# A change to a kernel

A Trainium2 kernel in Tile for eight cores. Each change is traced through the code before it is run; then its result is given, and at the end why.

## The inputs

From the reference program:

~~~python
D_MODEL = 1024
BATCH = 1
SEQ = 256
DEPTH = 2
ATT_GROUPS = ((128, 1), (512, 4), (2048, 16))
HEADS_PER_GROUP = 4
N_ATT_HEADS = HEADS_PER_GROUP * len(ATT_GROUPS)
ATT_HEAD_DIM = 64
ATT_WIDTH = N_ATT_HEADS * ATT_HEAD_DIM
ATT_OUT_WIDTH = HEADS_PER_GROUP * ATT_HEAD_DIM
BLOCK = 128
ALIBI_MAX = 8.0
NEG_INF = -1e30
RET_HEADS = 8
RET_KEY_DIM = 64
RET_VAL_DIM = 128
RET_QK_WIDTH = RET_HEADS * RET_KEY_DIM
RET_V_WIDTH = RET_HEADS * RET_VAL_DIM
RET_CHUNK = 128
ROPE_BASE = 10000.0
D_FF = 2816
N_EXPERTS = 8
TOP_K = 2
EPS = 1e-6
IN_SIZES = (ATT_WIDTH, ATT_WIDTH, ATT_WIDTH, RET_QK_WIDTH, RET_QK_WIDTH, RET_V_WIDTH, RET_V_WIDTH, D_MODEL, D_MODEL)
IN_COLS = sum(IN_SIZES)
IN_SPLIT_POINTS = tuple(int(v) for v in np.cumsum(IN_SIZES)[:-1])
kernel_name = 'hybrid_dilated_retention_moe_block'
_drawn_inputs = setup_float32
def setup_float32(seed: int = 0) -> dict:
    key = jax.random.key(0)
    ks = jax.random.split(key, 24)
    n_dense = (DEPTH + 1) // 2
    n_moe = DEPTH // 2
    f32 = jnp.float32
    def w(k, shape, fan_in):
        return jax.random.normal(k, shape, f32) * (fan_in ** -0.5)
    def gain(k, shape):
        return 1.0 + 0.05 * jax.random.normal(k, shape, f32)
    def bias(k, shape, scale):
        return scale * jax.random.normal(k, shape, f32)
    D = D_MODEL
    return {
        'x': jax.random.normal(ks[0], (BATCH, SEQ, D), f32),
        'c': jax.random.normal(ks[1], (BATCH, D), f32),
        'w_ada': w(ks[2], (DEPTH, D, 6 * D), D),
        'b_ada': bias(ks[3], (DEPTH, 6 * D), 0.02),
        'norm_pre_mix': gain(ks[4], (DEPTH, D)),
        'w_in': w(ks[5], (DEPTH, D, IN_COLS), D),
        'w_att_proj': w(ks[6], (DEPTH, ATT_OUT_WIDTH, D), ATT_OUT_WIDTH),
        'w_ret_proj': w(ks[7], (DEPTH, RET_V_WIDTH, D), RET_V_WIDTH),
        'w_mix_out': w(ks[8], (DEPTH, D, D), D),
        'norm_post_mix': gain(ks[9], (DEPTH, D)),
        'norm_pre_ffn': gain(ks[10], (DEPTH, D)),
        'w_ffn_gate': w(ks[11], (n_dense, D, D_FF), D),
        'w_ffn_up': w(ks[12], (n_dense, D, D_FF), D),
        'w_ffn_down': w(ks[13], (n_dense, D_FF, D), D_FF),
        'w_router': w(ks[14], (n_moe, D, N_EXPERTS), D),
        'b_router': bias(ks[15], (n_moe, N_EXPERTS), 0.01),
        'w_exp_gate': w(ks[16], (n_moe, N_EXPERTS, D, D_FF), D),
        'w_exp_up': w(ks[17], (n_moe, N_EXPERTS, D, D_FF), D),
        'w_exp_down': w(ks[18], (n_moe, N_EXPERTS, D_FF, D), D_FF),
        'norm_post_ffn': gain(ks[19], (DEPTH, D)),
    }
def setup_float32(seed=0):
    import zlib
    import numpy as np
    out = dict(_drawn_inputs(seed))
    spreads = {}
    factors = {'b_router': 8.0}
    for name, (base, spread) in spreads.items():
        noise = np.random.default_rng([zlib.crc32(name.encode()), seed]).standard_normal(out[name].shape)
        drawn = base * np.exp(spread * noise) if base else spread * noise
        out[name] = __import__('jax').numpy.asarray(drawn.astype(out[name].dtype))
    for name, factor in factors.items():
        out[name] = (out[name] * factor).astype(out[name].dtype)
    return out
def setup_inputs():
    return {k: jnp.asarray(v).astype(jnp.bfloat16) for k, v in setup_float32(0).items()}
~~~

## The kernel

This version passes the check below. Parts that the changes do not touch are left out, as marked.

~~~python
import numpy as np
import concourse.bass as bass
from concourse import dve_ops, mybir
BF = mybir.dt.bfloat16
HF = mybir.dt.float16
I32 = mybir.dt.int32
U32 = mybir.dt.uint32
F32 = mybir.dt.float32
A = mybir.ActivationFunctionType
O = mybir.AluOpType
AX = mybir.AxisListType.X
MESH = ("core_a", "core_b", "hbm")
GROUPS = [list(range(8))]
P = 128
EPS = 1e-6
WINDOW = 4
def input_shard_spec():
    return {
        "x": (None, None, MESH),
        "c": (None, MESH),
        "w_ada": (None, MESH, None),
        "norm_pre_mix": (None, MESH),
# ... lines 23 to 43 left out
    lg = np.log1p(-np.exp2(-5.0 - np.arange(8)))
# ... lines 45 to 47 left out
    core = np.zeros((8, 128, 256 + 768 + 2), np.float64)
# ... lines 49 to 60 left out
def kernel(tc, ins, outs):
# ... lines 62 to 68 left out
    iota_d = nc.inline_tensor(np.tile(np.arange(512, dtype=np.float16), (128, 1)), name="iota_tab")
    pid = nc.sync.partition_id()
    with (
        tc.sbuf_pool(name="const", bufs=1) as cp,
        tc.sbuf_pool(name="wts", bufs=6) as wp,
        tc.sbuf_pool(name="gp", bufs=2) as gpp,
        tc.sbuf_pool(name="comm", bufs=1) as cm,
        tc.sbuf_pool(name="work", bufs=2) as wk,
        tc.psum_pool(name="ps", bufs=7) as pp,
        tc.psum_pool(name="pw", bufs=1) as pwp,
    ):
        def psum(shape, dt=F32, name="ps"):
            return pp.tile(shape, dt, name=name, tag="ps")
        issued = []
        paced = mybir.DependencyInfo(mybir.DependencyClass.Sync, mybir.DependencyReason.SCHED_ONLY)
        def dma(out, in_, window=WINDOW):
            i = nc.sync.dma_start(out=out, in_=in_)
            if len(issued) >= window:
                tc.add_manual_dep(i.ins, issued[-window].ins.name, paced, reason="bound the load queue")
            issued.append(i)
            return i
        adma = nc.scalar.dma_start
        c_bf = cp.tile([P, 1], BF, name="c_bf")
        dma(out=c_bf[:], in_=ins["c"][:, :].rearrange("a (p o) -> (a p) o", o=1))
        xn = cp.tile([P, 2, P], BF, name="xn")
        dma(out=xn[:], in_=ins["x"][0, :, :].rearrange("(t p) d -> p t d", p=P))
        ada0 = wp.tile([P, 6144], BF, name="ada0", tag="W")
        for a in (0, 1024):
            dma(out=ada0[:, a : a + 1024], in_=ins["w_ada"][0, :, a : a + 1024])
        sv = cp.tile([20, P], BF, name="sv")
        tc.keep_in_program_order(nc.scalar.preload_act_table_set("exp_and_others"))
        pida = nc.scalar.partition_id()
        idf = cp.tile([P, P], F32, name="idf")
        adma(out=idf[:], in_=id_d[:, :])
        adma(out=sv[0:12, :], in_=ins["b_ada"].rearrange("l (v s p) -> s (l v) p", v=6, s=8)[bass.ds(pida, 1), :, :].rearrange("s a p -> (s a) p"))
        adma(out=sv[12:14, :], in_=ins["norm_pre_mix"][:, :])
        cf = cp.tile([P, 4], F32, name="cf")
        tc.keep_in_program_order(nc.scalar.activation(cf[:, 0:1], c_bf[:], A.Tanh, scale=0.5))
        tc.keep_in_program_order(nc.scalar.preload_act_table_set("natural_log_exp_and_others"))
        for i, n in enumerate(("norm_pre_mix", "norm_post_mix", "norm_pre_ffn", "norm_post_ffn")):
            if i:
                nc.gpsimd.dma_start(out=sv[12 + 2 * i : 14 + 2 * i, :], in_=ins[n][:, :])
        iota = cp.tile([P, 512], HF, name="iota")
        rope = cp.tile([P, 2, 256], F32, name="rope")
        core = cp.tile([P, 1026], F32, name="core")
        def load_w_in(l):
            w = wp.tile([P, 8, 960], BF, name=f"w_in{l}", tag="W")
            gt = gpp.tile([P, 6144], BF, name=f"gp{l}", tag="gp")
            wg = gt[:, 0:2048].rearrange("p (k c) -> p k c", k=8)
            src = ins["w_in"][l].rearrange("(k p) c -> p k c", p=P)
            def ld(dst0, n, base, step):
                off = nc.sync.snap(base + step * pid) if step else base
                dma(out=w[:, :, dst0 : dst0 + n], in_=src[:, :, bass.ds(off, n)])
            def ldj(dst0, base):
                off = nc.sync.snap(base + 64 * (pid // 2))
                dma(out=w[:, :, dst0 : dst0 + 64], in_=src[:, :, bass.ds(off, 64)])
            def ldk(dst, n, base, step):
                off = nc.sync.snap(base + step * pid)
                for k in (0, 4):
                    dma(out=dst[:, k : k + 4, :], in_=src[:, k : k + 4, bass.ds(off, n)])
            ld(0, 64, 2304, 64)
            ld(64, 64, 2816, 64)
            if l == 0:
                dma(out=rope[:], in_=rope_d[:, :, :])
            ldk(w[:, :, 256:384], 128, 3328, 128)
            ldj(384, 1536)
            ldj(448, 1792)
            ldj(512, 2048)
            ldj(576, 0)
            ldj(640, 256)
            if l == 0:
                cdst = core_d.rearrange("a p c -> (a p) c")[bass.ds(nc.sync.snap(pid * 128), 128), :]
                dma(out=core[:, 0:256], in_=cdst[:, 0:256])
                dma(out=core[:, 1024:1026], in_=cdst[:, 1024:1026])
            ldj(704, 768)
            ldj(768, 1024)
            ldj(832, 512)
            ldj(896, 1280)
            if l == 0:
                dma(out=core[:, 256:640], in_=cdst[:, 256:640])
                dma(out=core[:, 640:1024], in_=cdst[:, 640:1024])
            ldk(w[:, :, 128:256], 128, 4352, 128)
            if l == 0:
                for a in range(2048, 6144, 1024):
                    dma(out=ada0[:, a : a + 1024], in_=ins["w_ada"][0, :, a : a + 1024])
            for dst0, base in ((128, 6400), (0, 5376)):
                ldk(wg[:, :, dst0 : dst0 + 128], 128, base, 128)
            return w, wg, gt
        def load_proj(l, gt):
            wa = gt[0:64, 2048:2560].rearrange("p (j c) -> p j c", j=4)
            wr = gt[:, 2560:3584].rearrange("p (k c) -> p k c", k=8)
            wm = gt[:, 3584:4736].rearrange("p (k c) -> p k c", k=8)
            dma(out=wa, in_=ins["w_att_proj"][l].rearrange("(j p) c -> p j c", p=64))
            for dst, n in ((wr, "w_ret_proj"), (wm, "w_mix_out")):
                for k in (0, 4):
                    dma(out=dst[:, k : k + 4, 0:P], in_=ins[n][l, k * P : (k + 4) * P, :].rearrange("(k p) c -> p k c", p=P))
            return wa, wr, wm
        def load_ffn(gate, up, down, name, w=None):
            window = WINDOW if w is None else 6
            if w is None:
                w = wp.tile([P, 8704], BF, name=name, tag="W")
            g = w[:, 0:2816].rearrange("p (k c) -> p k c", k=8)
            u = w[:, 2816:5632].rearrange("p (k c) -> p k c", k=8)
            d = w[:, 5632:8704].rearrange("p (k c) -> p k c", k=3)
            for dst, srcw in ((g, gate), (u, up)):
                for k0, k1 in ((0, 3), (3, 6), (6, 8)):
                    dma(out=dst[:, k0:k1, :], in_=srcw[k0 * P : k1 * P, :].rearrange("(k p) c -> p k c", p=P), window=window)
            for k in range(2):
                dma(out=d[:, k, :], in_=down[k * P : (k + 1) * P, :], window=window)
            dma(out=d[0:96, 2, :], in_=down[256:352, :], window=window)
            return g, u, d, w
        w_in = [load_w_in(0)]
        adma(out=iota[:], in_=iota_d[:, :])
        proj = [load_proj(0, w_in[0][2])]
        ffn0 = load_ffn(ins["w_ffn_gate"][0], ins["w_ffn_up"][0], ins["w_ffn_down"][0], "ffn0")
        ada1 = wp.tile([P, 6144], BF, name="ada1", tag="W")
        for a in range(0, 6144, 1024):
            dma(out=ada1[:, a : a + 1024], in_=ins["w_ada"][1, :, a : a + 1024])
        w_in.append(load_w_in(1))
        proj.append(load_proj(1, w_in[1][2]))
        wrt = cp.tile([P, 8], BF, name="wrt")
        dma(out=wrt[:], in_=ins["w_router"][0, :, :])
        br = cp.tile([1, 8], BF, name="br")
        dma(out=br[:], in_=ins["b_router"][:, :])
        tri = cp.tile([P, P], BF, name="tri")
        nc.gpsimd.dma_start(out=tri[:], in_=tri_d[:, :])
        experts = []
        for e in range(8):
            if e < 6:
                experts.append(load_ffn(ins["w_exp_gate"][0, e], ins["w_exp_up"][0, e], ins["w_exp_down"][0, e], f"exp{e}"))
        def late_expert(e):
            experts.append(load_ffn(ins["w_exp_gate"][0, e], ins["w_exp_up"][0, e], ins["w_exp_down"][0, e], f"exp{e}", experts[e - 6][3]))
        idb = cp.tile([P, P], BF, name="idb")
        nc.vector.tensor_copy(idb[:], idf[:])
        idh = cp.tile([P, P], HF, name="idh")
        nc.vector.tensor_copy(idh[:], idf[:])
        ones_m = cp.tile([P, P], BF, name="ones_m")
        nc.vector.memset(ones_m[:], 1.0)
        ones_v = cp.tile([P, P], BF, name="ones_v")
        nc.vector.memset(ones_v[:], 1.0 / 128)
        eps_t = cp.tile([P, 1], F32, name="eps_t")
        nc.vector.memset(eps_t[:], EPS)
        eps4_t = cp.tile([P, 1], F32, name="eps4_t")
        nc.vector.memset(eps4_t[:], 4 * EPS)
        hs = cm.tile([P, 8, 768], BF, name="hs")
        hsf = hs[:].rearrange("p a b -> p (a b)").bitcast(HF)
        big = hsf[:, 0:2048].rearrange("p (r c) -> p r c", r=8)
        retd = hsf[:, 2048:4096].rearrange("p (r c) -> p r c", r=8)
        mrgd = hsf[:, 4096:6144].rearrange("p (r c) -> p r c", r=8)
        hsf3 = hsf.rearrange("p (r c) -> p r c", r=8)
        red = cm.tile([P, 8, 512], BF, name="red")
        redd = red[:].rearrange("p a b -> p (a b)").bitcast(HF)[:, 0:2048].rearrange("p (r c) -> p r c", r=8)
        find = red[:].rearrange("p a b -> p (a b)")[:, 0:2048].rearrange("p (t r d) -> p t r d", t=2, r=8)
        sd = cm.tile([P, 8, 24], F32, name="sd")
        e1d = cm.tile([P, 8, 24], F32, name="e1d")
        attd = red[0:64].rearrange("p a b -> p (a b)").bitcast(HF)[:, 2048:3072].rearrange("p (r c) -> p r c", r=8)
        modA = cm.tile([P, 8, 2], F32, name="modA")
        modB = cm.tile([P, 8, 4], F32, name="modB")
        modC = cm.tile([P, 8, 6], F32, name="modC")
        shared = [t[:] for t in (hs, red, sd, e1d, modA, modB, modC)]
        with tc.collective(replica_groups=GROUPS, shared_outs=shared, sems=36) as cc:
            nsem = [0]
            def xchg(dst, src, **kw):
                s = cc.sems[nsem[0]]
                nsem[0] += 1
                inc = cc.remote_dma_broadcast_einops(dst, src, remote_sem=s, **kw)
                cc.wait_inc(s, inc, acquire=[dst])
            hot = pwp.tile([P, 512], F32, name="hot")
            def warm(n, after=None):
                for i in range(n):
                    src = iota[:]
                    if i == 0 and after is not None:
                        src = after
                    m = nc.tensor.matmul(hot[:, 0 : src.free_size()], idb[:], src, start=True, stop=True, skip_group_check=True)
                    tc.keep_in_program_order(m)
            def table(name):
                i = nc.scalar.preload_act_table_set(name)
                tc.keep_in_program_order(i)
            def act(o, i, f, **kw):
                nc.scalar.activation(o, i, f, **kw)
            nc.vector.tensor_scalar(cf[:, 1:2], cf[:, 0:1], 0.5, 0.5, O.mult, O.add)
            nc.vector.tensor_tensor(cf[:, 3:4], cf[:, 1:2], c_bf[:], O.mult)
            ca = cp.tile([P, 2], BF, name="ca")
            nc.vector.tensor_copy(ca[:, 0:1], cf[:, 3:4])
            nc.vector.tensor_tensor(ca[:, 1:2], cf[:, 3:4], ca[:, 0:1], O.subtract)
            svT = cp.tile([P, 20], F32, name="svT")
            def transpose_vectors():
                pst = psum([P, 20], BF)
                tc.keep_in_program_order(nc.tensor.transpose(pst[:], sv[:], idb[0:20, 0:20]))
                nc.vector.tensor_copy(svT[:], pst[:])
            x = cp.tile([P, 2, P], F32, name="xres")
            nc.vector.tensor_copy(x[:], xn[:])
            mod = cp.tile([P, 12], F32, name="mod")
            def mod_part(ada, l, v0, nv, dst, late=False):
                ps = psum([P, nv * 8, 2])
                for v in range(nv):
                    for s in range(8):
                        o = ((v0 + v) * 8 + s) * P
                        nc.tensor.matmul(ps[:, v * 8 + s, :], ada[:, o : o + P], ca[:], start=True, stop=True)
                src = wk.tile([P, 8, nv], F32, name=f"ms{l}{v0}", bufs=1)
                lo = wk.tile([P, nv * 8], F32, name=f"ml{l}{v0}", bufs=1)
                tc.keep_in_program_order(nc.vector.tensor_copy(lo[:], ps[:, :, 1]))
                nc.vector.tensor_tensor(
                    src[:].rearrange("p s v -> p v s"),
                    ps[:, :, 0].rearrange("p (v s) -> p v s", v=nv),
                    lo[:].rearrange("p (v s) -> p v s", v=nv), O.add)
                xchg(dst[:], src[:], rearrange="R p S v -> S p R v")
                if (l, v0) == (0, 0):
                    transpose_vectors()
                if late:
                    return
                mod_recv(l, v0, nv, dst)
            def mod_recv(l, v0, nv, dst):
                o = l * 6 + v0
                nc.vector.tensor_reduce(mod[:, o : o + nv], dst[:].rearrange("p r v -> p v r"), AX, O.add)
                nc.vector.tensor_tensor(mod[:, o : o + nv], mod[:, o : o + nv], svT[:, o : o + nv], O.add)
            scal = cp.tile([P, 8], F32, name="scal")
            def pre_gain(l, ffn):
                o = l * 6 + 3 * ffn
                d = scal[:, l * 4 + 2 * ffn : l * 4 + 2 * ffn + 1]
                g = svT[:, 12 + 4 * ffn + l : 13 + 4 * ffn + l]
                nc.vector.scalar_tensor_tensor(d, mod[:, o + 1 : o + 2], 1.0, g, O.add, O.mult)
            def post_gain(l, ffn):
                o = l * 6 + 3 * ffn
                d = scal[:, l * 4 + 2 * ffn + 1 : l * 4 + 2 * ffn + 2]
                g = svT[:, 14 + 4 * ffn + l : 15 + 4 * ffn + l]
                nc.vector.tensor_tensor(d, mod[:, o + 2 : o + 3], g, O.mult)
            def gather_sum(dst, n):
                nc.vector.tensor_reduce(dst, sd[:, :, 0:n].rearrange("p r c -> p c r"), AX, O.add)
            def rstd(dst, src, doubled=False):
                act(dst, src, A.Ln, bias=(eps4_t if doubled else eps_t)[:], scale=1.0 / 1024)
                act(dst, dst, A.Exp, scale=-0.5)
            def square_sum(dst, src):
                j = wk.tile([P, P], BF, name="jq", tag="h5", bufs=4)
                return nc.scalar.activation(j[:], src, A.Square, accum_out=dst)
            def residual_stats(nq=4):
                st = wk.tile([P, 2, nq], F32, name=f"st{nq}")
                for t in range(2):
                    tc.keep_in_program_order(square_sum(st[:, t, nq - 1 : nq], x[:, t, :]))
                return st
            sent = []
            def send_hidden(r, g2, sh, dummies=7):
                hn = wk.tile([P, 2, P], HF, name="hnn", tag="h5", bufs=4)
                xs = wk.tile([P, 256], HF, name="xs")
                nc.vector.tensor_scalar(hn[:, 0, :], x[:, 0, :], r[:, 0, :], None, O.mult)
                act(hn[:, 1, :], x[:, 1, :], A.Copy, scale=r[:, 1, :])
                tp = [psum([P, P], HF) for _ in range(2)]
                for t in range(2):
                    nc.tensor.transpose(tp[t][:], hn[:, t, :], idh[:])
                sent.append(nc.vector.tensor_scalar(xs[:, 0:P], tp[0][:], g2, sh, O.mult, O.add))
                act(xs[:, P:256], tp[1][:], A.Identity, scale=g2, bias=sh)
                xchg(big, xs[:], repeat="R p c -> S p R c")
                warm(dummies, xs[:])
                return big
            def first_norm():
                st = residual_stats(1)
                xchg(sd[:, :, 0:2], st[:].rearrange("p t c -> p (t c)"), repeat="R p c -> S p R c")
                r = wk.tile([P, 2, 1], F32, name="rxn", bufs=1)
                gather_sum(r[:].rearrange("p t c -> p (t c)"), 2)
                rstd(r[:], r[:])
                return send_hidden(r, scal[:, 0:1], mod[:, 0:1])
            def exchange_stats(yn, grow, st, doubled, dummies=12, waiting=None):
                nq = st.shape[2]
                gy = wk.tile([P, 2, P], F32, name="gy", tag="f", bufs=6)
                for t in range(2):
                    y = yn[t][:, 0:P]
                    nc.vector.tensor_tensor(gy[:, t, :], y, grow, O.mult)
                    square_sum(st[:, t, 0:1], y)
                    if t:
                        j = wk.tile([P, P], BF, name="j1", tag="h5", bufs=4)
                        nc.vector.scalar_tensor_tensor(j[:], gy[:, t, :], 1.0, gy[:, t, :], O.mult, O.mult, accum_out=st[:, t, 1:2])
                    else:
                        square_sum(st[:, t, 1:2], gy[:, t, :])
                    j = wk.tile([P, P], BF, name="j2", tag="h5", bufs=4)
                    nc.vector.scalar_tensor_tensor(j[:], gy[:, t, :], 2.0, x[:, t, :], O.mult, O.mult, accum_out=st[:, t, 2:3])
                    if nq > 4:
                        nc.vector.tensor_copy(st[:, t, 3:11], yn[t][:, P : P + 8])
                        nc.vector.tensor_tensor(st[:, t, 3:11], yn[t][:, P + 8 : P + 16], st[:, t, 3:11], O.add)
                n = 2 * nq
                xchg(sd[:, :, 0:n], st[:].rearrange("p t c -> p (t c)"), repeat="R p c -> S p R c")
                if waiting:
                    waiting()
                warm(dummies)
                s = wk.tile([P, 2, nq], F32, name=f"sum{nq}")
                gather_sum(s[:].rearrange("p t c -> p (t c)"), n)
                ry = wk.tile([P, 2, 1], F32, name="ryn", bufs=1)
                rx = wk.tile([P, 2, 1], F32, name="rxn", bufs=1)
                u = wk.tile([P, 2, 1], F32, name="un", bufs=1)
# ... lines 357 to 359 left out
                nc.vector.tensor_tensor(u[:], u[:], ry[:], O.mult)
                last = nc.vector.tensor_tensor(u[:], s[:, :, nq - 1 : nq], u[:], O.add)
                rstd(rx[:], u[:])
                with tc.issue_after(last.ins):
                    for t in range(2):
                        nc.vector.scalar_tensor_tensor(x[:, t, :], gy[:, t, :], ry[:, t, :], x[:, t, :], O.mult, O.add)
                return s, ry, rx, last
            def norm_pair(yn, grow, st, g2, sh, doubled=False, dummies=(12, 7), waiting=None):
                _, ry, rx, _ = exchange_stats(yn, grow, st, doubled, dummies[0], waiting)
                return send_hidden(rx, g2, sh, dummies[1])
            def half_tanh(src):
                t = wk.tile([P, 256], F32, name="ht", tag="f", bufs=6)
                act(t[:], src, A.Tanh, scale=0.5)
                return t
            def mixer(l, h, mid, ahead, idle, between):
                w, wg, _ = w_in[l]
                wa, wr, wm = proj[l]
                def projT(c0, w=w):
                    ps = psum([P, 256])
                    for k in range(8):
                        nc.tensor.matmul(ps[:], w[:, k, c0 : c0 + P], h[:, k, :], start=(k == 0), stop=(k == 7))
                    return ps
                qk = projT(0)
                sw = wk.tile([P, 256], F32, name="sw", tag="f", bufs=6)
                for b in range(4):
                    q = b ^ 1
                    nc.scalar.copy(sw[b * 32 : b * 32 + 32, :], qk[q * 32 : q * 32 + 32, :])
                rc = wk.tile([P, 256], F32, name="rc", tag="f", bufs=6)
                nc.vector.tensor_tensor(rc[:], qk[:], rope[:, 0, :], O.mult)
                nc.vector.tensor_tensor(sw[:], sw[:], rope[:, 1, :], O.mult)
                qT = wk.tile([64, 256], HF, name="qT", tag="hm", bufs=7)
                kT = wk.tile([64, 256], HF, name="kT", tag="hm", bufs=7)
                nc.vector.tensor_tensor(kT[:], rc[64:128, :], sw[64:128, :], O.add)
                nc.vector.tensor_tensor(qT[:], rc[0:64, :], sw[0:64, :], O.add)
                v = wk.tile([P, 2, 320], HF, name="v", tag="B15", bufs=5)
                for t in range(2):
                    vp = psum([P, 320])
                    for k in range(8):
                        nc.tensor.matmul(vp[:], h[:, k, t * P : (t + 1) * P], w[:, k, 256:576], start=(k == 0), stop=(k == 7))
                    nc.scalar.copy(v[:, t, :], vp[:])
                qa = projT(576)
                qA = wk.tile([P, P], HF, name="qA", bufs=1)
                qt = wk.tile([P, P], F32, name="qt", tag="hm", bufs=7)
# ... lines 403 to 408 left out
                t0 = wk.tile([P, 256], HF, name="t0", tag="hm", bufs=7)
                t1 = wk.tile([P, P], HF, name="t1", bufs=1)
# ... lines 411 to 413 left out
                kA = wk.tile([P, 256], HF, name="kA", tag="hm", bufs=7)
                nc.scalar.copy(kA[:], ka[:])
                ro = psum([P, 256])
                nc.tensor.matmul(ro[:], v[:, 0, 0:P], t0[:], start=True, stop=False)
                nc.tensor.matmul(ro[:, P:256], v[:, 1, 0:P], t1[:], start=False, stop=True)
                sq = wk.tile([P, 256], BF, name="sq", tag="h5", bufs=4)
                act(sq[:], ro[:], A.Square)
                qb = projT(832)
                qB = wk.tile([64, P], HF, name="qB", bufs=1)
                kB = wk.tile([64, 256], HF, name="kB", tag="hm", bufs=7)
                nc.scalar.copy(kB[:], qb[64:128, :])
                qt2 = wk.tile([64, P], F32, name="qt2", tag="hm", bufs=7)
                nc.vector.tensor_scalar(qt2[:], qb[0:64, 0:P], core[0:64, 1024:1025], None, O.mult)
# ... lines 427 to 430 left out
                rr = wk.tile([P, 256], F32, name="rr", tag="f", bufs=6)
# ... lines 432 to 434 left out
                rq = wk.tile([P, 256], F32, name="rq", tag="f", bufs=6)
                nc.vector.scalar_tensor_tensor(rq[:], ro[:], 0.5, rr[:], O.mult, O.mult)
                s_sb = wk.tile([P, 3, 256], F32, name="s_sb", tag="A4", bufs=4)
                nm = wk.tile([P, 5], F32, name="nm")
                for g, (ql, kr) in enumerate(((qA[0:64, :], kA[0:64, :]), (qA[64:128, :], kA[64:128, :]), (qB[:], kB[:]))):
                    sp = psum([P, 256])
                    nc.tensor.matmul(sp[:], ql, kr, start=True, stop=True)
                    nc.vector.custom_op(
                        dve_ops.TENSOR_TENSOR_REDUCE_ADD_MIN, out=s_sb[:, g, :], in0=sp[:], in1=core[:, 256 + 256 * g : 512 + 256 * g],
                        s0=(3.0e38 if g == 0 else nm[:, g - 1 : g]), s1=-1.0, accum_out=nm[:, g : g + 1])
                gp = projT(128)
                mid()
                pb = wk.tile([P, 6, P], HF, name="pb", tag="B15", bufs=5)
                act(pb[:].rearrange("p a b -> p (a b)"), s_sb[:].rearrange("p g k -> p (g k)"), A.Exp, scale=-1.0, bias=nm[:, 2:3], accum_out=nm[:, 3:4])
                sg = half_tanh(gp[:])
                nc.vector.reciprocal(nm[:, 4:5], nm[:, 3:4])
                dg = wk.tile([P, P], HF, name="dg", bufs=1)
                nc.vector.tensor_scalar(dg[:], idf[:], nm[:, 4:5], None, O.mult)
                pT = wk.tile([P, 6, P], HF, name="pT", tag="B15", bufs=5)
                for i0, n in ((0, 4), (4, 2)):
# ... lines 455 to 457 left out
                    if i0:
                        nc.scalar.copy(pT[:, i0 : i0 + n, :], tp[:])
                    else:
                        nc.vector.tensor_copy(pT[:, i0 : i0 + n, :], tp[:])
                nc.vector.scalar_tensor_tensor(sg[:], sg[:], 1.0, gp[:], O.add, O.mult)
                rt = wk.tile([P, 256], HF, name="rt", tag="hm", bufs=7)
                nc.vector.tensor_tensor(rt[:], sg[:], rq[:], O.mult)
                xchg(retd, rt[:], repeat="R p c -> S p R c")
                ao = psum([64, P])
                for i in range(6):
                    g, t = i // 2, i % 2
                    nc.tensor.matmul(ao[:], v[:, t, 128 + 64 * g : 192 + 64 * g], pT[:, i, :], start=(i == 0), stop=(i == 5))
                at = wk.tile([64, P], HF, name="at", bufs=1)
                nc.scalar.copy(at[:], ao[:])
                xchg(attd, at[:], repeat="R p c -> S p R c")
                ahead()
                gr = projT(128, wg)
                ga = projT(0, wg)
                sr = half_tanh(gr[:])
                sa = half_tanh(ga[:])
                idle()
                rp = psum([P, 256])
                for k in range(8):
                    nc.tensor.matmul(rp[:], wr[:, k, :], retd[:, k, :], start=(k == 0), stop=(k == 7))
                nc.vector.scalar_tensor_tensor(sr[:], sr[:], 1.0, rp[:], O.add, O.mult)
                ap_ = psum([P, 256])
                for j in range(4):
                    nc.tensor.matmul(ap_[:], wa[:, j, :], attd[:, 2 * j : 2 * j + 2, :].rearrange("p a b -> p (a b)"), start=(j == 0), stop=(j == 3))
                nc.vector.scalar_tensor_tensor(sa[:], sa[:], 1.0, ap_[:], O.add, O.mult)
                mg = wk.tile([P, 256], HF, name="mg", tag="hm", bufs=7)
                merged = nc.vector.tensor_tensor(mg[:], sa[:], sr[:], O.add)
                xchg(mrgd, mg[:], repeat="R p c -> S p R c")
                table("natural_log_exp_and_others")
                with tc.issue_after(merged.ins):
                    between()
                warm(7, mg[:])
                n = P + 16 * l
                yn = [psum([P, n]) for _ in range(2)]
                for t in range(2):
                    for k in range(8):
                        nc.tensor.matmul(yn[t][:], mrgd[:, k, t * P : (t + 1) * P], wm[:, k, 0:n], start=(k == 0), stop=(k == 7))
                return yn
            def ffn_hidden(wts, h):
                g, u = wts[0], wts[1]
                table("silu_and_others")
                hid = wk.tile([P, 3, 256], HF, name="hid", tag="B15", bufs=5)
                for f in range(3):
# ... lines 505 to 511 left out
                    sg = wk.tile([P, 256], F32, name="fsg", tag="f", bufs=6)
# ... lines 513 to 516 left out
            def reduce_y(yb, between):
                xchg(redd, yb[:], rearrange="R p S c -> S p R c")
                between()
                warm(8)
                yn = [psum([P, P]) for _ in range(2)]
                for t in range(2):
                    for r in range(8):
                        nc.tensor.matmul(yn[t][:], redd[:, r, t * P : (t + 1) * P], idb[:], start=(r == 0), stop=(r == 7))
                return yn
            def ffn(wts, h, between):
                hid = ffn_hidden(wts, h)
                d = wts[2]
                yb = wk.tile([P, 8, 256], HF, name="yb", tag="A4", bufs=4)
                for m in range(8):
# ... lines 531 to 534 left out
                    if m % 2:
                        nc.scalar.copy(yb[:, m, :], ps[:])
                    else:
                        nc.vector.tensor_copy(yb[:, m, :], ps[:])
                return reduce_y(yb, between)
            def rows_of(dst, cols, n):
                hi = wk.tile([P, 4], BF, name="hir", bufs=1)
                lo = wk.tile([P, 4], F32, name="lor", bufs=1)
                nc.vector.tensor_copy(hi[:, 0:n], cols)
                nc.vector.tensor_tensor(lo[:, 0:n], cols, hi[:, 0:n], O.subtract)
                ps = psum([P, n, P])
                for j, v in enumerate((cols, lo[:])):
                    dg = wk.tile([P, n, P], BF, name="dgr", tag="f", bufs=6)
                    for i in range(n):
                        nc.vector.tensor_scalar(dg[:, i, :], idb[:], v[:, i : i + 1], None, O.mult)
                    nc.tensor.matmul(ps[:].rearrange("p a b -> p (a b)"), ones_m[:], dg[:].rearrange("p a b -> p (a b)"), start=(j == 0), stop=(j == 1))
                nc.scalar.copy(dst, ps[:].rearrange("p a b -> p (a b)"))
            def split(src, n, name):
                hl = wk.tile([P, 2, n], BF, name=name, bufs=1)
                nc.vector.tensor_copy(hl[:, 0, :], src)
                nc.vector.tensor_tensor(hl[:, 1, :], src, hl[:, 0, :], O.subtract)
                return hl
            def prep_wm():
                wm = proj[1][2]
                tp = psum([P, 8, P], BF)
                for k in range(8):
                    tc.keep_in_program_order(nc.tensor.transpose(tp[:, k, :], wm[:, k, 0:P], idb[:]))
                keep["tp"] = tp
            def prep_router():
                nat = wk.tile([P, 256], F32, name="nat", bufs=1)
                wm = proj[1][2]
                wmT = wk.tile([P, 8, P], BF, name="wmT", tag="A4", bufs=4)
                tc.keep_in_program_order(nc.scalar.copy(wmT[:], keep["tp"][:]))
                gg = wk.tile([P, 1], F32, name="gg", bufs=1)
                nc.vector.tensor_tensor(gg[:], scal[:, 5:6], scal[:, 6:7], O.mult)
                gw = wk.tile([P, 8], F32, name="gw", bufs=1)
# ... lines 571 to 580 left out
            def prep_x():
# ... lines 582 to 584 left out
                xg = wk.tile([P, 256], F32, name="xgr", tag="f", bufs=6)
                nc.vector.tensor_scalar(xg[:], pf[:], scal[:, 6:7], None, O.mult)
                hl = wk.tile([P, 2, 257], HF, name="hl", bufs=1)
# ... lines 588 to 591 left out
                sh = wk.tile([P, 2, P], HF, name="shb", tag="h5", bufs=4)
                nc.vector.tensor_copy(sh[:], hl[:, :, 256:257].to_broadcast([P, 2, P]))
                b8 = wk.tile([1, 8], BF, name="b8", bufs=1)
                tc.keep_in_program_order(nc.vector.tensor_scalar(b8[:], br[:], 0.125, None, O.mult))
                keep["hl"] = hl, sh, b8
            def prep_logits():
                hl, sh, b8 = keep["hl"]
                lp = psum([P, 3, 8])
                for t in range(2):
                    for i in range(2):
                        nc.tensor.matmul(lp[:, t, :], hl[:, i, t * P : (t + 1) * P], wrt[:], start=(i == 0), stop=(i == 1))
                for i in range(2):
                    nc.tensor.matmul(lp[:, 2, :], sh[:, i, :], wrt[:], start=(i == 0), stop=False)
                nc.tensor.matmul(lp[:, 2, :], ones_m[0:1, :], b8[:], start=False, stop=True)
                e1 = wk.tile([P, 24], F32, name="e1", bufs=1)
                nc.vector.tensor_copy(e1[:], lp[:].rearrange("p a b -> p (a b)"))
                xchg(e1d[:], e1[:], repeat="R p c -> S p R c")
            def early1():
                e1 = wk.tile([P, 24], F32, name="e1s", bufs=1)
                nc.vector.tensor_reduce(e1[:], e1d[:].rearrange("p r c -> p c r"), AX, O.add)
                nc.vector.tensor_copy(rope[:, 0, 0:P], keep["nat"][:, P:256])
                e1s.append(e1)
            def router_pair(yn, nat, st, e1):
                s, ry, rx, last = exchange_stats(yn, nat[:, 0:P], st, True, 20)
                lg = wk.tile([P, 2, 8], F32, name="lg", bufs=1)
                with tc.issue_after(last.ins):
                    for t in range(2):
                        nc.vector.scalar_tensor_tensor(lg[:, t, :], s[:, t, 3:11], ry[:, t, :], e1[:, 8 * t : 8 * t + 8], O.mult, O.add)
                for t in range(2):
                    nc.vector.scalar_tensor_tensor(lg[:, t, :], lg[:, t, :], rx[:, t, :], e1[:, 16:24], O.mult, O.add)
                xw = wk.tile([P, 2, P], HF, name="xw", tag="h5", bufs=4)
                for t in range(2):
                    nc.scalar.copy(xw[:, t, :], x[:, t, :])
                xchg(hsf3[:, :, 512:768], xw[:].rearrange("p t d -> p (t d)"), repeat="R p c -> S p R c")
                def hidden():
                    hn = wk.tile([P, 2, P], HF, name="hn", bufs=1)
                    tc.keep_in_program_order(nc.vector.tensor_scalar(hn[:, 0, :], x[:, 0, :], rx[:, 0, :], None, O.mult))
                    act(hn[:, 1, :], x[:, 1, :], A.Copy, scale=rx[:, 1, :])
                    return hn
                return lg, hidden
            def route2(pl, hidden):
                tp = wk.tile([P, 2, 8], F32, name="tp8", bufs=1)
                ix = wk.tile([P, 2, 8], U32, name="ix", bufs=1)
                ixf = wk.tile([P, 2, 2, 1], F32, name="ixf", bufs=1)
                sm = wk.tile([P, 2, 4], F32, name="sm", bufs=1)
                oh = wk.tile([P, 2, 2, 8], BF, name="oh", bufs=1)
                mk = wk.tile([P, 2, 8], BF, name="mk", bufs=1)
                mt = wk.tile([P, 8], BF, name="mt", bufs=1)
                cs = wk.tile([P, 9], BF, name="cs", bufs=1)
# ... lines 641 to 661 left out
                gt = gpp.tile([P, 6144], BF, name="gt", tag="gp")
                gtf = gt[:].bitcast(HF)
                G = gtf[:, 0:2048].rearrange("p (t i s) -> p t i s", t=2, i=2)
# ... lines 665 to 667 left out
                junk = wk.tile([P, 8], F32, name="junk")
                pin = tc.keep_in_program_order
                for t in range(2):
                    for i in range(2):
                        pin(nc.vector.scalar_tensor_tensor(junk[:], pq[:, t, 0:8], 1.0, oh[:, t, i, :], O.mult, O.mult, accum_out=sm[:, t, 2 * i : 2 * i + 1]))
                for a in (0, 256):
                    for t in range(2):
                        for i in range(2):
                            pin(nc.vector.tensor_scalar(G[:, t, i, a : a + 256], iota[:, a : a + 256], sm[:, t, 2 * i : 2 * i + 1], None, O.is_equal))
                tabf = wk.tile([1, 2, 16], F32, name="tabf", bufs=1)
                tabi = wk.tile([1, 2, 16], I32, name="tabi", bufs=1)
# ... lines 679 to 683 left out
                wt = wk.tile([P, 2, 3], F32, name="wt", bufs=1)
# ... lines 685 to 689 left out
                def combine():
# ... lines 691 to 694 left out
                    def turn():
                        tps = psum([P, 4, 256], HF)
                        for t in range(2):
                            for c in range(4):
                                pin(nc.tensor.transpose(tps[:, c, t * P : (t + 1) * P], Gw[:, t, c * P : (c + 1) * P], idh[:]))
                        pin(nc.scalar.copy(GwT, tps[:]))
                        return GwT
                    return turn
                return hn, tabi, G, combine
            def moe(hn, tabi, G, combine):
                hsel = wk.tile([P, 512], BF, name="hsel", tag="f", bufs=6)
# ... lines 706 to 718 left out
                yes = [wk.tile([P, 8, 256], BF, name=f"ye{i}", tag="A4", bufs=4) for i in range(2)]
                for e in range(6):
                    if e < 2:
                        tc.keep_in_program_order(nc.gpsimd.memset(yes[e][:], 0.0))
                    tc.keep_in_program_order(nc.gpsimd.memset(experts[e][2][96:128, 2, :], 0.0))
                why = "expert lengths and starts are clamped before they are stored"
                PE, ACT, DVE, POOL = (mybir.EngineType.PE, mybir.EngineType.Activation, mybir.EngineType.DVE, mybir.EngineType.Pool)
                pin = tc.keep_in_program_order
                def regs(row, n, eng, lo, hi):
                    ld, val = nc.values_load_multi_w_load_instructions(
                        tabi[0:1, row, 0:n], engines=[eng], min_val=lo, max_val=hi, skip_runtime_bounds_check_because=why)
                    for i in ld:
                        pin(i)
                    return val
                def shapes(eng, first, n, dims):
                    r = [eng.shape_register(first + e) for e in range(8)]
                    for e in (0, 4):
                        pin(eng.move_shape(r[e : e + 4], [[(1, n[i])] + dims for i in range(e, e + 4)]))
                    return r
# ... lines 738 to 746 left out
                yp = gpp.tile([P, 8, 768], BF, name="yp", tag="gp")
                hes = {0: hs}
                def unpack(e):
                    if 0 < e < 8:
                        hes[e] = wk.tile([P, 8, 256], BF, name="he", tag="A4", bufs=4)
                        pin(nc.vector.tensor_copy(hes[e][:], hs[:, :, bass.ds(oV[e], 256)]))
                def gu(e):
                    w = experts[e][3]
                    he = hes[e]
                    a = psum([P, 2, 256])
                    b = psum([P, 2, 256])
                    c = psum([P, 2, 256])
                    sil = wk.tile([P, 3, 256], BF, name="sil", tag="B15", bufs=5)
                    hid = wk.tile([P, 3, 256], BF, name="hide", tag="B15", bufs=5)
                    def mm(q, base, f):
                        for k in range(8):
                            o = base + k * 352 + f * P
                            pin(nc.tensor.matmul(q.shape_from_register(rP[e]), w[:, o : o + P], he[:, k, 0:256].shape_from_register(rP[e]), start=(k == 0), stop=(k == 7), skip_group_check=True))
                    for f in range(2):
                        mm(a[:, f, :], 0, f)
                    for f in range(2):
                        mm(b[:, f, :], 2816, f)
                    mm(c[:, 0, :], 0, 2)
                    mm(c[:, 1, :], 2816, 2)
                    sa, sc = rA2[e], rA[e]
                    vc = rV[e]
                    pin(nc.scalar.activation(sil[:, 0:2, :].shape_from_register(sa), a[:].shape_from_register(sa), A.Silu))
                    pin(nc.scalar.activation(sil[:, 2, :].shape_from_register(sc), c[:, 0, :].shape_from_register(sc), A.Silu))
                    for f, u in enumerate((b[:, 0, :], b[:, 1, :], c[:, 1, :])):
                        pin(nc.vector.custom_op(dve_ops.TENSOR_TENSOR_REDUCE, out=hid[:, f, :].shape_from_register(vc), in0=u.shape_from_register(vc), in1=sil[:, f, :].shape_from_register(vc), s0=0.0, s1=1.0))
                    return hid
                def down(e, hid):
                    d = experts[e][2]
                    ye = yes[e % 2]
                    for q in range(4):
# ... lines 782 to 792 left out
                    else:
                        pin(nc.gpsimd.tensor_copy(yp[:, :, bass.ds(oG[e], 256)], ye[:]))
                    if e < 2:
                        late_expert(e + 6)
                unpack(1)
                unpack(2)
                prev = gu(0)
                for e in range(1, 8):
                    cur = gu(e)
                    if e == 1:
                        GwT = turn()
                    unpack(e + 2)
                    down(e - 1, prev)
                    prev = cur
                down(7, prev)
                table("natural_log_exp_and_others")
                for a in (0, 256):
                    xchg(red[:, :, a : a + 256], yp[:, :, a : a + 256], rearrange="R p S c -> S p R c")
                warm(8)
                yn = [psum([P, P]) for _ in range(4)]
                ys = wk.tile([P, 4, P], HF, name="ys", tag="f", bufs=6)
                yt = [psum([P, P]) for _ in range(2)]
                for c in range(4):
                    for r in range(8):
                        nc.tensor.matmul(yn[c][:], red[:, r, c * P : (c + 1) * P], idb[:], start=(r == 0), stop=(r == 7))
                    if c % 2:
                        nc.vector.tensor_copy(ys[:, c, :], yn[c][:])
                    else:
                        nc.scalar.copy(ys[:, c, :], yn[c][:])
                for t in range(2):
                    for c in range(4):
                        nc.tensor.matmul(yt[t][:], GwT[:, c, t * P : (t + 1) * P], ys[:, c, :], start=(c == 0), stop=(c == 3))
                return yt
            def final(yt, grow):
                ym = wk.tile([P, 260], HF, name="ym", bufs=1)
                ss = wk.tile([P, 2], F32, name="ssn", bufs=1)
                for t in range(2):
                    square_sum(ss[:, t : t + 1], yt[t][:])
                    nc.vector.tensor_tensor(ym[:, t * P : (t + 1) * P], yt[t][:], grow, O.mult)
                sb = ym[:, 256:260].bitcast(BF)
                nc.vector.tensor_copy(sb[:, 0:2], ss[:])
                nc.vector.tensor_tensor(sb[:, 2:4], ss[:], sb[:, 0:2], O.subtract)
                xchg(hsf3[:, :, 0:260], ym[:], repeat="R p c -> S p R c")
                sr = wk.tile([P, 2], F32, name="srn", bufs=1)
                nc.vector.tensor_reduce(sr[:], hs[:, :, 256:260].rearrange("p r (h t) -> p t r h", h=2), mybir.AxisListType.XY, O.add)
                act(sr[:], sr[:], A.Ln, bias=eps_t[:], scale=1.0 / 1024)
                act(sr[:], sr[:], A.Exp, scale=-0.5)
                xo = wk.tile([P, 2, 8, P], BF, name="xo", tag="A4", bufs=4)
                tm = wk.tile([P, 8, P], HF, name="tm", tag="A4", bufs=4)
                act(tm[:], hsf3[:, :, P:256], A.Copy, scale=sr[:, 1:2])
                for a in (0, 4):
                    nc.vector.scalar_tensor_tensor(xo[:, 0, a : a + 4, :], hsf3[:, a : a + 4, 0:P], sr[:, 0:1], hsf3[:, a : a + 4, 512:640], O.mult, O.add)
                    nc.sync.dma_start(out=out[0, 0:P, a * P : (a + 4) * P], in_=xo[:, 0, a : a + 4, :].rearrange("p r d -> p (r d)"))
                nc.vector.tensor_tensor(xo[:, 1, :, :], tm[:], hsf3[:, :, 640:768], O.add)
                nc.scalar.dma_start(out=out[0, P:256, :], in_=xo[:, 1, :, :].rearrange("p r d -> p (r d)"))
            mod_part(ada0, 0, 0, 2, modA)
            pre_gain(0, 0)
            h = first_norm()
            keep = {}
            def gains0():
                mod_recv(0, 2, 4, modB)
                post_gain(0, 0)
                pre_gain(0, 1)
                post_gain(0, 1)
            rows0 = wk.tile([P, 256], F32, name="rows0", tag="A4", bufs=4)
            def rows():
                rows_of(rows0[:], scal[:, 1:4:2], 2)
                keep["st"] = residual_stats()
            def nothing():
                pass
            def mod0():
                mod_part(ada0, 0, 2, 4, modB, late=True)
                warm(2)
            yn = mixer(0, h, mod0, gains0, rows, nothing)
            h = norm_pair(yn, rows0[:, 0:P], keep["st"], scal[:, 2:3], mod[:, 3:4], True)
            st = residual_stats()
            def mod1():
                mod_part(ada1, 1, 0, 6, modC)
                for f in range(2):
                    pre_gain(1, f)
                    post_gain(1, f)
            yn = ffn(ffn0, h, mod1)
            h = norm_pair(yn, rows0[:, P:256], st, scal[:, 4:5], mod[:, 6:7], dummies=(8, 2), waiting=prep_wm)
            with tc.issue_after(sent[-1].ins):
                keep["nat"] = prep_router()
            warm(3)
            st = residual_stats(12)
            e1s = []
            yn = mixer(1, h, lambda: warm(4), prep_x, prep_logits, early1)
            lg, hidden = router_pair(yn, keep["nat"], st, e1s[0])
            yt = moe(*route2(lg, hidden))
            final(yt, rope[:, 0, 0:P])
~~~

## The check

Each version is built for the chip and then run in the instruction-level simulator with its race detector on. The run must end, and the outputs must be finite and agree with the reference within bounds. A version can fail by a data race, a semaphore race, a deadlock, NaN or inf, wrong values, a read of memory that it has not written, or a refusal by the build. The simulator fills memory that was never written with NaN and refuses most reads of bytes that still belong to an earlier tile. Tile gives a tile its slot at its first write; tiles of one tag take their slots in the order in which the code first writes them, while other ready work may be reordered; a deadlock over slots is found when the kernel is built. The race detector takes semaphore waits and drains, with what follows from them, as order. Queue order serves between TensorE's matmuls and transposes, except in the row-tile case below; on another engine it does not order a compute instruction's write after an earlier compute instruction's read, whatever the distance. It also counts as data races, when nothing orders them, two engines on one PSUM bank and 32-partition quadrant, reads included; two matmuls from different row tiles of one tiling mode into one bank and quadrant; and two Pool instructions in which different Q7 cores both read or both write the same 16 partitions, the cores being counted from each operand's start partition. A wait on an engine's compute instruction covers its earlier compute instructions. Most reads of SBUF or PSUM bytes last written under another tensor's name are refused, padding included.

## Change 1, to the kernel above

~~~diff
--- before.py
+++ after.py
@@ -87,6 +87,8 @@
                 tc.add_manual_dep(i.ins, issued[-window].ins.name, paced, reason="bound the load queue")
             issued.append(i)
             return i
+        def gate(piece, event):
+            tc.add_manual_dep(piece.ins, event.ins.name, paced, reason="let an exchange go first")
         adma = nc.scalar.dma_start
         c_bf = cp.tile([P, 1], BF, name="c_bf")
         dma(out=c_bf[:], in_=ins["c"][:, :].rearrange("a (p o) -> (a p) o", o=1))
@@ -176,7 +178,7 @@
             for k in range(2):
                 dma(out=d[:, k, :], in_=down[k * P : (k + 1) * P, :], window=window)
             dma(out=d[0:96, 2, :], in_=down[256:352, :], window=window)
-            return g, u, d, w
+            return g, u, d, w, issued[-9:]
         w_in = [load_w_in(0)]
         adma(out=iota[:], in_=iota_d[:, :])
         proj = [load_proj(0, w_in[0][2])]
@@ -225,7 +227,8 @@
         modA = cm.tile([P, 8, 2], F32, name="modA")
         modB = cm.tile([P, 8, 4], F32, name="modB")
         modC = cm.tile([P, 8, 6], F32, name="modC")
-        shared = [t[:] for t in (hs, red, sd, e1d, modA, modB, modC)]
+        xd = cm.tile([P, 8, 256], HF, name="xd")
+        shared = [t[:] for t in (xd, hs, red, sd, e1d, modA, modB, modC)]
         with tc.collective(replica_groups=GROUPS, shared_outs=shared, sems=36) as cc:
             nsem = [0]
             def xchg(dst, src, **kw):
@@ -307,6 +310,7 @@
                     tc.keep_in_program_order(square_sum(st[:, t, nq - 1 : nq], x[:, t, :]))
                 return st
             sent = []
+            keep = {}
             def send_hidden(r, g2, sh, dummies=7):
                 hn = wk.tile([P, 2, P], HF, name="hnn", tag="h5", bufs=4)
                 xs = wk.tile([P, 256], HF, name="xs")
@@ -340,7 +344,7 @@
                     else:
                         square_sum(st[:, t, 1:2], gy[:, t, :])
                     j = wk.tile([P, P], BF, name="j2", tag="h5", bufs=4)
-                    nc.vector.scalar_tensor_tensor(j[:], gy[:, t, :], 2.0, x[:, t, :], O.mult, O.mult, accum_out=st[:, t, 2:3])
+                    keep["st", nq] = nc.vector.scalar_tensor_tensor(j[:], gy[:, t, :], 2.0, x[:, t, :], O.mult, O.mult, accum_out=st[:, t, 2:3])
                     if nq > 4:
                         nc.vector.tensor_copy(st[:, t, 3:11], yn[t][:, P : P + 8])
                         nc.vector.tensor_tensor(st[:, t, 3:11], yn[t][:, P + 8 : P + 16], st[:, t, 3:11], O.add)
@@ -468,7 +472,7 @@
                     g, t = i // 2, i % 2
                     nc.tensor.matmul(ao[:], v[:, t, 128 + 64 * g : 192 + 64 * g], pT[:, i, :], start=(i == 0), stop=(i == 5))
                 at = wk.tile([64, P], HF, name="at", bufs=1)
-                nc.scalar.copy(at[:], ao[:])
+                keep["at", l] = nc.scalar.copy(at[:], ao[:])
                 xchg(attd, at[:], repeat="R p c -> S p R c")
                 ahead()
                 gr = projT(128, wg)
@@ -485,7 +489,7 @@
                     nc.tensor.matmul(ap_[:], wa[:, j, :], attd[:, 2 * j : 2 * j + 2, :].rearrange("p a b -> p (a b)"), start=(j == 0), stop=(j == 3))
                 nc.vector.scalar_tensor_tensor(sa[:], sa[:], 1.0, ap_[:], O.add, O.mult)
                 mg = wk.tile([P, 256], HF, name="mg", tag="hm", bufs=7)
-                merged = nc.vector.tensor_tensor(mg[:], sa[:], sr[:], O.add)
+                merged = keep["mg", l] = nc.vector.tensor_tensor(mg[:], sa[:], sr[:], O.add)
                 xchg(mrgd, mg[:], repeat="R p c -> S p R c")
                 table("natural_log_exp_and_others")
                 with tc.issue_after(merged.ins):
@@ -619,10 +623,10 @@
                         nc.vector.scalar_tensor_tensor(lg[:, t, :], s[:, t, 3:11], ry[:, t, :], e1[:, 8 * t : 8 * t + 8], O.mult, O.add)
                 for t in range(2):
                     nc.vector.scalar_tensor_tensor(lg[:, t, :], lg[:, t, :], rx[:, t, :], e1[:, 16:24], O.mult, O.add)
-                xw = wk.tile([P, 2, P], HF, name="xw", tag="h5", bufs=4)
+                xw = wk.tile([P, 2, P], HF, name="xw", bufs=1)
                 for t in range(2):
                     nc.scalar.copy(xw[:, t, :], x[:, t, :])
-                xchg(hsf3[:, :, 512:768], xw[:].rearrange("p t d -> p (t d)"), repeat="R p c -> S p R c")
+                keep["xw"] = xw
                 def hidden():
                     hn = wk.tile([P, 2, P], HF, name="hn", bufs=1)
                     tc.keep_in_program_order(nc.vector.tensor_scalar(hn[:, 0, :], x[:, 0, :], rx[:, 0, :], None, O.mult))
@@ -799,6 +803,8 @@
                 prev = gu(0)
                 for e in range(1, 8):
                     cur = gu(e)
+                    if e == 7:
+                        xchg(xd[:], keep["xw"][:].rearrange("p t d -> p (t d)"), repeat="R p c -> S p R c")
                     if e == 1:
                         GwT = turn()
                     unpack(e + 2)
@@ -841,14 +847,13 @@
                 tm = wk.tile([P, 8, P], HF, name="tm", tag="A4", bufs=4)
                 act(tm[:], hsf3[:, :, P:256], A.Copy, scale=sr[:, 1:2])
                 for a in (0, 4):
-                    nc.vector.scalar_tensor_tensor(xo[:, 0, a : a + 4, :], hsf3[:, a : a + 4, 0:P], sr[:, 0:1], hsf3[:, a : a + 4, 512:640], O.mult, O.add)
+                    nc.vector.scalar_tensor_tensor(xo[:, 0, a : a + 4, :], hsf3[:, a : a + 4, 0:P], sr[:, 0:1], xd[:, a : a + 4, 0:P], O.mult, O.add)
                     nc.sync.dma_start(out=out[0, 0:P, a * P : (a + 4) * P], in_=xo[:, 0, a : a + 4, :].rearrange("p r d -> p (r d)"))
-                nc.vector.tensor_tensor(xo[:, 1, :, :], tm[:], hsf3[:, :, 640:768], O.add)
+                nc.vector.tensor_tensor(xo[:, 1, :, :], tm[:], xd[:, :, P:256], O.add)
                 nc.scalar.dma_start(out=out[0, P:256, :], in_=xo[:, 1, :, :].rearrange("p r d -> p (r d)"))
             mod_part(ada0, 0, 0, 2, modA)
             pre_gain(0, 0)
             h = first_norm()
-            keep = {}
             def gains0():
                 mod_recv(0, 2, 4, modB)
                 post_gain(0, 0)
@@ -882,3 +887,8 @@
             lg, hidden = router_pair(yn, keep["nat"], st, e1s[0])
             yt = moe(*route2(lg, hidden))
             final(yt, rope[:, 0, 0:P])
+            piece = [w[4] for w in experts]
+            gate(piece[0][6], sent[1])
+            gate(piece[3][0], keep["at", 1])
+            gate(piece[3][7], keep["mg", 1])
+            gate(piece[4][4], keep["st", 12])
~~~

### Trace

1. The hunks in order:
   - `gate` adds a manual dependency.
   - `load_ffn` also returns `issued[-9:]`.
   - A shared tile `xd` [128, 8, 256] fp16 joins `cm` and `shared`.
   - `keep = {}` moves above `send_hidden`.
   - `keep["st", nq]`, `keep["at", l]` and `keep["mg", l]` record instructions.
   - `xw` leaves tag `h5` for its own single buffer, and its exchange into `hsf3[:, :, 512:768]` goes.
   - At `e == 7` in `moe`, the exchange of `xw` goes to `xd`.
   - `final` reads `xd` in two places, and the later `keep = {}` goes.
   - Four gates are added at the end.

2. Indices of the pieces. `load_ffn` issues three gate loads, three up loads, two for `d` and one partial `d`: 3+3+2+1 = 9, so `issued[-9:]` is exactly this expert's list. For e = 0, index 6 is `d[:, 0, :]`. For e = 3, index 0 is the first gate slice and index 7 is `d[:, 1, :]`. For e = 4, index 4 is the second up slice. The printed uses of the tuple are by index (`wts[2]`, `experts[e][3]`), so a fifth member breaks none of them. `late_expert` appends before the list comprehension, giving eight entries.

3. Are the events those intended? `send_hidden` appends once per call: `first_norm` gives `sent[0]`, the pair after mixer 0 gives `sent[1]`, the pair after the dense FFN `sent[2]`. `keep["st", 12]` exists because `residual_stats(12)` makes `st.shape[2]` 12, and t = 1 leaves the last instruction. `keep["at", 1]` and `keep["mg", 1]` come from the second mixer. The tuple keys do not meet the string key `"st"`. `keep` is bound before any of these functions is called, and nothing resets it later.

4. Could a gate close a cycle? Each gate makes an early-written DMA wait for an event written later. Before expert 0 the Sync list holds `ffn0`, `ada1`, `w_in1`, `proj[1]`, `wrt` and `br`. Thus everything that `sent[1]`, `at`, `mg` and `st` of layer 1 consume is loaded by DMAs in front of the gated ones. The pacing edge `issued[-window]` points backwards only. Expert weights are first read in `moe`, after all four events. No event depends on a gated piece or on one paced behind it.

5. Slots of tag `W`, six buffers. The first writes run `ada0`, `w_in0`, `ffn0`, `ada1`, `w_in1`, `exp0`, filling six. Then `exp1` takes a released slot, as do `exp2` to `exp5`: five successors for the five earlier tiles. Holding `exp3` until `at` of layer 1 also holds the first writes of `exp4` and `exp5`. Does anything before `at` need a later `W` tile? The mixer reads `w_in1`, already sixth or earlier in order. `exp0`'s sixth piece is gated, but its tile is allotted at piece 0. `exp6` and `exp7` reuse tiles through `w=`. The order stays acyclic.

6. The `gp` tag has two buffers: `gp0`, `gp1`, `gt`, `yp`. None of its loads is gated, and `gp1` is loaded before `exp0`. The pinned Pool `memset`s on `experts[e][2][96:128, 2, :]` wait for slots that step 5 shows are eventually granted.

7. The moved exchange. Source `xw` is written by `nc.scalar.copy(xw[:, t, :], x[:, t, :])` for t = 0 and 1 in `router_pair`, after the two updates of `x`. No printed line updates `x` afterwards, and one buffer with one tile means nothing reuses its bytes. At e = 7 the exchange therefore sends final values. The loop `range(1, 8)` reaches 7 once, so the count of `xchg` calls, and so the use of semaphores, is unchanged.

8. Destination. Each sender R fills `xd[:, R, 0:256]`; eight rows of 256 cover the tile. No core reads or writes `xd` earlier, so a remote write that arrives early meets no earlier reader. `cc.wait_inc(s, inc, acquire=[dst])` precedes `final`'s reads of `xd[:, a:a+4, 0:P]` and `xd[:, :, P:256]`. Both are SBUF fp16 operands from partition 0 on VectorE, and both slices were written under the name `xd`.

9. Did the removed wait order anything else? The old exchange wrote columns 512:768 of `hs`. Cross-core reuse of `hs` for the packets (lines partly left out) needs every core to have finished reading `mrgd`. The `sd` exchange gives that: a core's statistics derive from `yn`, whose matmuls read `mrgd`, and `lg` needs all cores' statistics. The exchange of `xw` was no part of that chain.

10. Does `unpack` now read unwritten memory? `hs[:, :, bass.ds(oV[e], 256)]` may reach column 767 if a start is near 512. `big`, `retd` and `mrgd` together cover flat elements 0 to 6143 of the same tile, so those bytes were written under `hs`. Finite fp16 bits cannot be a bf16 inf or NaN: bf16's all-ones exponent contains fp16's all-ones exponent. Columns beyond an expert's length fall outside the shape-register count, whose clamps are left out.

11. Space. Growth is 4096 + 512 = 4608 bytes per partition.
    - `wts`: 6 × 17408 = 104448.
    - `gp`: 2 × 12288 = 24576.
    - `comm`: 22400 + 4096 = 26496.
    - `const`: about 11200.
    - `work`, shared tags: 2048 + 6144 + 3584 + 7680 + 16384 = 35840.
    - `work`, printed small tiles with `xw`: about 8640.

    The sum is near 211200. The Trainium skill's SBUF page puts the usable space at about 208 KiB, 212992 bytes. That leaves some 1800 bytes for tiles in left-out lines. The printed sum fits; the unseen part cannot be added.

12. The `h5` change. One allocation leaves the four-buffer rotation, which only relaxes it; the copies into `xw` no longer wait for an `h5` release.

13. Weighing. No printed line gives a cycle, an unordered access or an unwritten read. The riskiest new access is `final`'s read of `xd`, closed by the acquire in `xchg`. The remaining doubt is SBUF space, where the margin is thin and part of the code is unseen. The forecast is a pass.

Verdict before the run: it passes the check (chance of passing: 77 in 100).

### Result

The version passed the check.

## Why change 1 passed

A near version failed with a data race:

~~~text
concourse.bass_interp.WorkerRaceCondition: Worker process crashed during simulation: 1 (exit code 1), 3 (exit code 1), 4 (exit code 1), 6 (exit code 1), 7 (exit code 1), 8 (exit code 1)
Worker 1 raised bass_rust.RaceCondition: Multi-core race on hs_298: prior op issued by core 0, current op issued by core 5 (detected on core 0)
WRITE(hs_298) without proper synchronization with prior op READ(hs_298) which is core 0 DVE instruction #225, but this WRITE is only synchronized with core 0 DVE instructions through #201.
[cut]
~~~

From that version to this one:

~~~diff
--- before.py
+++ after.py
@@ -228,5 +228,6 @@
         modB = cm.tile([P, 8, 4], F32, name="modB")
         modC = cm.tile([P, 8, 6], F32, name="modC")
-        shared = [t[:] for t in (hs, red, sd, e1d, modA, modB, modC)]
+        xd = cm.tile([P, 8, 256], HF, name="xd")
+        shared = [t[:] for t in (xd, hs, red, sd, e1d, modA, modB, modC)]
         with tc.collective(replica_groups=GROUPS, shared_outs=shared, sems=36) as cc:
             nsem = [0]
@@ -804,5 +805,5 @@
                     cur = gu(e)
                     if e == 7:
-                        xchg(hsf3[:, :, 512:768], keep["xw"][:].rearrange("p t d -> p (t d)"), repeat="R p c -> S p R c")
+                        xchg(xd[:], keep["xw"][:].rearrange("p t d -> p (t d)"), repeat="R p c -> S p R c")
                     if e == 1:
                         GwT = turn()
@@ -847,7 +848,7 @@
                 act(tm[:], hsf3[:, :, P:256], A.Copy, scale=sr[:, 1:2])
                 for a in (0, 4):
-                    nc.vector.scalar_tensor_tensor(xo[:, 0, a : a + 4, :], hsf3[:, a : a + 4, 0:P], sr[:, 0:1], hsf3[:, a : a + 4, 512:640], O.mult, O.add)
+                    nc.vector.scalar_tensor_tensor(xo[:, 0, a : a + 4, :], hsf3[:, a : a + 4, 0:P], sr[:, 0:1], xd[:, a : a + 4, 0:P], O.mult, O.add)
                     nc.sync.dma_start(out=out[0, 0:P, a * P : (a + 4) * P], in_=xo[:, 0, a : a + 4, :].rearrange("p r d -> p (r d)"))
-                nc.vector.tensor_tensor(xo[:, 1, :, :], tm[:], hsf3[:, :, 640:768], O.add)
+                nc.vector.tensor_tensor(xo[:, 1, :, :], tm[:], xd[:, :, P:256], O.add)
                 nc.scalar.dma_start(out=out[0, P:256, :], in_=xo[:, 1, :, :].rearrange("p r d -> p (r d)"))
             mod_part(ada0, 0, 0, 2, modA)
~~~

The easiest place to break is the late send at `if e == 7:`. It pushes `xw` into every core's memory, and nothing in the sender's progress shows that a peer has finished reading there.

In the near version the destination was `hsf3[:, :, 512:768]`, part of `hs`. Each core still copies from `hs` in `unpack`, with `hs[:, :, bass.ds(oV[e], 256)]`, a register-held start whose bounds are in left-out lines; any start above 256 reaches those columns. The message reports core 5's write to `hs_298` against a read by core 0's DVE instruction #225, with order known only through #201. That read is likely one of the `unpack` copies; the message does not name the line.

Here `xd` is a separate tile. No line reads it before `final`, and only this push writes it. `cc.wait_inc(s, inc, acquire=[dst])` makes `final`'s two reads wait for all senders. In the starting kernel the push into `hs` stood in `router_pair`, before the `unpack` reads, and the `sd` exchange covered the earlier `mrgd` reads.

The rule, from the message and the settled facts: a push needs order against the receiver's earlier reads, and `acquire=` orders only this core's later accesses.

On a chip. No chip run of this version is shown, and a pass in the simulator leaves that open.

The trace in hindsight. Step 8 decided it: "No core reads or writes `xd` earlier", with the acquire before `final`'s reads. Step 9 adds that the removed `hs` exchange ordered nothing else needed. One count is wrong: step 5 calls `exp0`'s gated piece the sixth, but `piece[0][6]` is the seventh of nine, as the index in step 2 has it; nothing rests on it. Recounted, step 11's sum holds: 104448 + 24576 + 26496 + 11200 + 35840 + 8640 = 211200, leaving about 1,600 bytes below about 212,800. The pass settles that doubt, since the left-out tiles fit too, and the doubt over gates and `W` slots in steps 4 and 5, since the build found no cycle. Steps 9, 10 and 11 rested partly on left-out lines. The trace did not ask what a late push into `hs` would meet.

To carry over. When a cross-core push is moved later, list every receiver's reads of the destination that may still be pending and find what orders them before the send. A fresh tile with no earlier reader removes the question if its later reads are acquired.
